# Transformer with gated linear attention, softmax attention, convolution and feed-forward

A Trainium2 kernel in raw Bass, and a series of changes to it. Each change is traced through the code, then its result is given.

The program is built as five instruction queues (`sp`, `pe`, `dve`, `act`, `pool`), in which `do` adds one to the engine's semaphore and returns a token that other queues await through `wait`. Weights stream by DMA through the six slots of `RING`, each with its own semaphore, and a slot is loaded again only after the matmuls that read it. Each of the first two layers normalises `XT` into `HT`, runs gated linear attention, softmax attention, a depthwise convolution and a feed-forward block, and adds their results to `XT` through `residual`. Many products split their operands into an F32R upper part and a remainder, and F32 and F32R views such as `Z` and `ZR` share the same bytes. Matmul results rotate through PSUM banks whose `free` token names the last reader, and `fence` joins the engines between phases.

## The inputs

The reference program's inputs, by name, type and shape:

~~~text
x: float32 [1, 256, 1024]
c: float32 [1, 1024]
ctx: float32 [1, 256, 1024]
c_ctx: float32 [1024]
w_ada: float32 [2, 1024, 6144]
b_ada: float32 [2, 6144]
w_in: float32 [2, 1024, 9760]
q_norm: float32 [2, 128]
k_norm: float32 [2, 128]
w_att_o: float32 [2, 1024, 1024]
gla_w_a2: float32 [2, 2, 16, 512]
gla_b_a: float32 [2, 2, 512]
gla_norm: float32 [2, 256]
w_gla_o: float32 [2, 1024, 1024]
conv_w_dw: float32 [2, 31, 1, 1024]
conv_b_dw: float32 [2, 1024]
conv_ln_g: float32 [2, 1024]
conv_ln_b: float32 [2, 1024]
w_conv_o: float32 [2, 1024, 1024]
w_out: float32 [2, 1024, 1024]
ln1_g: float32 [2, 1024]
ln1_b: float32 [2, 1024]
w_ff_gate: float32 [2, 1024, 2816]
w_ff_up: float32 [2, 1024, 2816]
w_ff_down: float32 [2, 2816, 1024]
ln2_g: float32 [2, 1024]
ln2_b: float32 [2, 1024]
positions_2: int32 [1, 256]
attn_pre_norm_2: float32 [2, 1024]
attn_post_norm_2: float32 [2, 1024]
ffn_pre_norm_2: float32 [2, 1024]
ffn_post_norm_2: float32 [2, 1024]
w_in_2: float32 [2, 1024, 2844]
b_forget_2: float32 [2, 4]
b_nsa_gate_2: float32 [2, 24]
cmp_pos_k_2: float32 [2, 32, 64]
cmp_w1_k_2: float32 [2, 2048, 256]
cmp_w2_k_2: float32 [2, 256, 64]
cmp_pos_v_2: float32 [2, 32, 64]
cmp_w1_v_2: float32 [2, 2048, 256]
cmp_w2_v_2: float32 [2, 256, 64]
w_out_2: float32 [2, 1024, 1024]
w_up_2: float32 [2, 1024, 5632]
conv_w_2: float32 [2, 3, 5632]
conv_b_2: float32 [2, 5632]
w_down_2: float32 [2, 2816, 1024]
~~~

## The kernel

This version passes the check below. Parts that the changes do not touch are left out, as marked.

~~~python
from contextlib import ExitStack
import numpy as np
import concourse.bass as bass
from concourse import mybir
ALU = mybir.AluOpType
ACT = mybir.ActivationFunctionType
AXX = mybir.AxisListType.X
F32 = mybir.dt.float32
F32R = mybir.dt.float32r
BF16 = mybir.dt.bfloat16
I32 = mybir.dt.int32
P = 128
DEPTH = 2
EPS = 1e-6
ALPHA = (2.0 * DEPTH) ** 0.25
NSLOT = 6
NFF = 22
SCALE1 = 128.0 ** -0.5
SCALE2 = 0.125
MASKED = -(2.0 ** 100)
COLS = [
    ("b_ada", 48), ("q_norm", 1), ("k_norm", 1), ("gla_norm", 2), ("conv_b_dw", 8),
# ... lines 23 to 26 left out
COL_AT = {}
# ... lines 28 to 32 left out
NCOL = _at
class Engine:
    def __init__(self, name):
        self.name, self.queue, self.count, self.seen = name, [], 0, {}
        self.sem = None
        self.early = []
    def wait(self, *tokens):
        for t in tokens:
            if t is None:
                continue
            if isinstance(t, list):
                self.wait(*t)
                continue
            sem, value = t
            if self.seen.get(id(sem), 0) < value:
                self.seen[id(sem)] = value
                self.queue.append(lambda e, sem=sem, value=value: e.wait_ge(sem, value))
    def do(self, make, *tokens):
        self.wait(*tokens)
        self.count += 1
        self.queue.append(lambda e: make(e).then_inc(self.sem, 1))
        return (self.sem, self.count)
    def quiet(self, make, *tokens):
        self.wait(*tokens)
        self.queue.append(make)
    def dma(self, out, in_, sem, *tokens):
        self.wait(*tokens)
        self.queue.append(lambda e: e.dma_start(out, in_).then_inc(sem, 16))
    def at(self, place, instructions):
        self.early.append((place, instructions))
    def whole(self):
        found, at = [], 0
        for place, instructions in self.early:
            found += self.queue[at:place] + instructions
            at = place
        return found + self.queue[at:]
    def now(self):
        return (self.sem, self.count)
class Bank:
    def __init__(self, ap):
        self.ap, self.free = ap, None
def bc(ap, axis, n):
    a = ap.unsqueeze(axis)
    shape = list(a.shape)
    shape[axis] = n
    return a.to_broadcast(shape)
def program(nc, A, out):
    with ExitStack() as ctx:
        def sb(name, shape, dt=F32):
            return ctx.enter_context(nc.sbuf_tensor(name, shape, dt))
        def sem(name):
            return ctx.enter_context(nc.semaphore(name))
# ... lines 85 to 91 left out
        def placed(name, shape):
            at = (nc.sbuf_base + 31) // 32 * 32
            return sb(name, shape), at
        def over(name, shape, at):
            return nc.alloc_sbuf_tensor_at(name, shape, F32R, offset=at)
        XT = sb("XT", [P, 8, 512])
        HT, at_ht = placed("HT", [P, 8, 512])
        MG, at_mg = placed("MG", [P, 8, 512])
        MGF = MG[:, :, :].rearrange("p a b -> p (a b)")
        RING, at_ring = placed("RING", [P, NSLOT, 1024])
        AR, at_ar = placed("AR", [P, 20480])
        CM = sb("CM", [P, 8, P])
        Z, at_z = placed("Z", [P, 7168])
        CG = Z[:, 0:5120]
        LGX = Z[:, 5120:7168].rearrange("p (k n) -> p k n", k=4)
        RINGL = over("RINGL", [P, NSLOT, 1024], at_ring)
        HTR = over("HTR", [P, 8, 512], at_ht)
        HTH = over("HTH", [P, 8, 512], at_z)
        ZR = over("ZR", [P, 7168], at_z)
        WH1 = over("WH1", [P, 3, 1024], at_z + 4 * 4096)
        MGR = over("MGR", [P, 8, 512], at_mg)
# ... lines 113 to 115 left out
        ARR = over("ARR", [P, 20480], at_ar)
        ROPE = sb("ROPE", [P, 2, 256])
        COL = sb("COL", [P, NCOL + 2])
        MOD = sb("MOD", [P, 2, 48, 2])
        WA, at_wa = placed("WA", [P, 2, 512])
        WAR = over("WAR", [P, 2, 512], at_wa)
        CVW = sb("CVW", [P, 248])
        SM = sb("SM", [P, 320])
        ROWS = sb("ROWS", [2, 1024])
        RS, at_rs = placed("RS", [P, 3, 512])
        RSR = over("RSR", [P, 3, 512], at_rs)
        banks = [Bank(ctx.enter_context(nc.psum_tensor(f"PS{i}", [P, 512], F32))) for i in range(8)]
        turn = [0]
        in_turn = [6]
        def ps():
            b = banks[turn[0] % in_turn[0]]
            turn[0] += 1
            return b
        ONES, M1024, M256, M128, IDENT, R1, R2, ZERO = (CM[:, i, :] for i in range(8))
        def mm(out_, lhsT, rhs, start, stop, *tokens):
            pe.quiet(lambda e: e.matmul(out_, lhsT, rhs, start=start, stop=stop), *tokens)
        def mmt(out_, lhsT, rhs, start, stop, *tokens):
            return pe.do(lambda e: e.matmul(out_, lhsT, rhs, start=start, stop=stop), *tokens)
        def transpose(out_, in_, n, *tokens):
            return pe.do(lambda e: e.transpose(out_, in_, IDENT[0:n, 0:n]), *tokens)
        def tt(eng, out_, a, b, op, *tokens):
            return eng.do(lambda e: e.tensor_tensor(out_, a, b, op), *tokens)
        def ts(eng, out_, a, s1, s2, op0, op1, *tokens):
            if op1 is None:
                return eng.do(lambda e: e.tensor_scalar(out_, a, s1, None, op0), *tokens)
            return eng.do(lambda e: e.tensor_scalar(out_, a, s1, s2, op0, op1), *tokens)
        def stt(out_, a, s, b, op0, op1, *tokens):
            return dve.do(lambda e: e.scalar_tensor_tensor(out=out_, in0=a, scalar=s, in1=b, op0=op0, op1=op1),
                          *tokens)
        def copy(out_, a, *tokens):
            return dve.do(lambda e: e.tensor_copy(out_, a), *tokens)
        def recip(out_, a, *tokens):
            return dve.do(lambda e: e.reciprocal(out_, a), *tokens)
        def rmax(out_, a, *tokens):
            return dve.do(lambda e: e.tensor_reduce(out_, a, AXX, ALU.max), *tokens)
        def af(out_, a, f, *tokens, bias=0.0, scale=1.0, total=None):
            if total is not None:
                return act.do(lambda e: e.activation(out_, a, f, bias=bias, scale=scale, accum_out=total), *tokens)
            return act.do(lambda e: e.activation(out_, a, f, bias=bias, scale=scale), *tokens)
        def fence(hold_pe=True):
            now = [e.now() for e in (pe, dve, act, pool) if e.count]
            for e in (pe, dve, act, pool):
                if e is not pe or hold_pe:
                    e.wait(now)
            return now
        def col(name, l, i=0, rows=P):
            c = COL_AT[name, l] + i
            return COL[0:rows, c:c + 1]
# ... lines 169 to 173 left out
        def used_up(i):
            slot_free[i], slot_place[i] = pe.now(), len(act.queue)
        def load(src, width=1024):
            i = nload[0] % NSLOT
            nload[0] += 1
            sp_place[0] = max(sp_place[0], slot_place[i])
            slot_uses[i] += 1
            sp.dma(RING[:, i, 0:width], src, slot_sem[i], slot_free[i])
            return i, (slot_sem[i], 16 * slot_uses[i])
        def blocks(name, l, ct, kt_total=8):
            n = (kt_total + 7) // 8
            found = []
            for j in range(n):
                k = min(8, kt_total - 8 * j)
                i, t = load(A[name][l, ct, :, 8 * j * P:(8 * j + k) * P], k * P)
                found.append((i, t, 8 * j, k))
            return found
        side = [None]
        def beside(n):
            for _ in range(n if side[0] is not None else 0):
                if next(side[0], 0) == 0:
                    side[0] = None
                    break
# ... lines 197 to 199 left out
        def split_phase(ring):
            uppers.update(ring=ring, n=ring.shape[1], floor=len(act.queue), marks=[], free={}, first=split_at[0])
        def split(slot, t, width):
# ... lines 203 to 205 left out
            j = k % uppers["n"]
            uppers["marks"].append(len(act.queue))
            place = max(uppers["marks"][max(0, k - 2)] if k else uppers["floor"], sp_place[0])
            ring, free = uppers["ring"], uppers["free"].get(j)
            wait = [lambda e, t=t: e.wait_ge(*t)] + ([lambda e, f=free: e.wait_ge(*f)] if free else [])
            act.at(place, wait + [lambda e: e.activation(ring[:, j, 0:width], RING[:, slot, 0:width], ACT.Copy)
                                  .then_inc(s_wh, 1)])
            pool.wait((s_wh, n + 1))
            pool.queue.append(lambda e: e.tensor_tensor(RINGL[:, slot, 0:width], RING[:, slot, 0:width],
                                                        ring[:, j, 0:width], ALU.subtract).then_inc(s_wl, 1))
            return j, (s_wl, n + 1)
        def project(name, l, ct, src, cols, kt_total=8, width=P, after=None):
            b = ps()
            n = cols.stop - cols.start
            pe.wait(b.free, after)
            for i, t, k0, k in blocks(name, l, ct, kt_total):
                if isinstance(src, (tuple, list)):
                    u, t = split(i, t, k * P)
                    w_up, w_lo = uppers["ring"][:, u, :], RINGL[:, i, :]
                    pe.wait(t)
                    for j in range(k):
                        kt = k0 + j
                        pe.wait(src[2][kt])
                        c = slice(j * P, j * P + width)
                        o = b.ap[0:width, 0:n]
                        mm(o, w_up[:, c], src[0](kt, cols), kt == 0, False)
                        mm(o, w_up[:, c], src[1](kt, cols), False, False)
                        (mmt if j == k - 1 else mm)(o, w_lo[:, c], src[0](kt, cols), False, kt == kt_total - 1)
                    uppers["free"][u] = pe.now()
                else:
                    pe.wait(t)
                    for j in range(k):
                        kt = k0 + j
                        (mmt if j == k - 1 else mm)(
                            b.ap[0:width, 0:n], RING[:, i, j * P:j * P + width], src[:, kt, cols],
                            kt == 0, kt == kt_total - 1)
                used_up(i)
            return b, pe.now()
        def project_tok(name, l, g, tiles, width, per, emit, src=None):
            bs = [ps() for _ in tiles]
            pe.wait([b.free for b in bs])
            for q in range(8 // per):
                i, t = load(A[name][l, g * (8 // per) + q, :, 0:per * width], per * width)
# ... lines 249 to 251 left out
                pe.wait(t)
                for b, tile in zip(bs, tiles):
                    for j in range(per):
                        kt = per * q + j
                        x, w = slice(tile * P, tile * P + P), slice(j * width, (j + 1) * width)
                        o = b.ap[:, 0:width]
                        last = mmt if j == per - 1 else mm
                        if src is None:
                            last(o, HT[:, kt, x], RING[:, i, w], kt == 0, kt == 7)
                        else:
                            w_up, w_lo = uppers["ring"][:, u, w], RINGL[:, i, w]
# ... lines 263 to 268 left out
            tok = pe.now()
            for n, b in enumerate(bs):
                b.free = emit(n, b, tok)
        def of(t, at=0, n=512):
            if len(t.shape) == 3:
                return lambda k, c: t[:, k, c]
            return lambda k, c: t[:, at + n * k + c.start:at + n * k + c.stop]
        def among(*tiles):
            return lambda k, c: tiles[k][:, c]
        def part(full, upper, lower, k, cols, *tokens):
            t = act.do(lambda e: e.activation(upper(k, cols), full(k, cols), ACT.Copy), *tokens)
            return dve.do(lambda e: e.tensor_tensor(lower(k, cols), full(k, cols), upper(k, cols), ALU.subtract), t)
        def parts(full, upper, lower, cols, *tokens):
            return upper, lower, [part(full, upper, lower, k, cols, *tokens) for k in range(8)]
        nconst = [0]
        def const(dst, src):
            sp.dma(dst, src, s_const)
            nconst[0] += 16
        const(CM[:, :, :], A["cm"])
        const(COL[:, :], A["cols"])
        const(XT[:, :, 0:256], A["x"])
        const(XT[:, :, 256:512], A["ctx"])
        const(CG[:, :], A["cg"])
        const(ROPE[:, :, :], A["rope1"])
        const(SM[:, 0:16], A["cc"])
        for e in (pe, dve, act, pool):
            e.wait((s_const, nconst[0]))
        late = []
        def reload(dst, src, *tokens):
            late.append((sem(f"s_late{len(late)}"), 16))
            sp_place[0] = len(act.queue)
            sp.dma(dst, src, late[-1][0], *tokens)
            return late[-1]
        XA, CA = slice(0, 256), slice(256, 512)
        BOTH = slice(0, 512)
        def silu_of(eng_out, in_, *tokens):
            return af(eng_out, in_, ACT.Silu, *tokens)
        SC = SM[:, 16:32].rearrange("p (k n) -> p k n", n=2)
        t_sc = silu_of(SC, SM[:, 0:16].rearrange("p (n k) -> p k n", n=2))
        def over_features(src, nk, mean, n, *tokens):
            b = ps()
            pe.wait(b.free, *tokens)
            for kt in range(nk):
                (mmt if kt == nk - 1 else mm)(b.ap[:, 0:n], mean, src(kt), kt == 0, kt == nk - 1)
            return b, pe.now()
        def rstd_of(b, t, n, i, *tokens):
            r = RS[:, i, 0:n]
            b.free = af(r, b.ap[:, 0:n], ACT.Sqrt, t, dve.now(), *tokens, bias=COL[:, NCOL:NCOL + 1])
            return r, recip(r, r, b.free)
        def center_scale(src, dst, sq, cols, t_in):
            n = cols.stop - cols.start
            b, t = over_features(lambda k: src[:, k, cols], 8, M1024, n, t_in)
            fill(1)
            b2 = ps()
            pe.wait(b2.free)
            for h in range(2):
                ks = slice(4 * h, 4 * h + 4)
                t1 = tt(dve, dst[:, ks, cols], src[:, ks, cols], bc(b.ap[:, 0:n], 1, 4), ALU.subtract, t)
                t2 = af(sq[:, ks, 0:n], dst[:, ks, cols], ACT.Square, t1)
                pe.wait(t2)
                for k in range(4 * h, 4 * h + 4):
                    (mmt if k % 4 == 3 else mm)(b2.ap[:, 0:n], M1024, sq[:, k, 0:n], k == 0, k == 7)
            b.free = t1
            t3 = pe.now()
            fill(1)
            r, t3 = rstd_of(b2, t3, n, 0)
            out_t = []
            for h in range(2):
                ks = slice(4 * h, 4 * h + 4)
                out_t.append(tt(dve, dst[:, ks, cols], dst[:, ks, cols], bc(r, 1, 4), ALU.mult, t3))
            return out_t
        def modulate(l, cols, shift, scale, upper):
            sq = AR[:, 0:4096].rearrange("p (k n) -> p k n", k=8)
            ts_ = center_scale(XT, HT, sq, cols, None)
            toks = []
            for k in range(8):
                for s, c in ((0, XA), (1, CA)):
                    if c.start >= cols.start and c.stop <= cols.stop:
                        t = af(HT[:, k, c], HT[:, k, c], ACT.Identity, ts_[k // 4],
                               bias=MOD[:, l, 8 * shift + k, s:s + 1], scale=MOD[:, l, 8 * scale + k, s:s + 1])
                toks.append(part(of(HT), upper, of(HTR), k, cols, t))
            return upper, of(HTR), toks
        def post(cols, g, b, l, t_in):
            sq = AR[:, 0:4096].rearrange("p (k n) -> p k n", k=8)
            ts_ = center_scale(XT, XT, sq, cols, t_in)
            for k in range(8):
                af(XT[:, k, cols], XT[:, k, cols], ACT.Identity, ts_[k // 4],
                   bias=col(b, l, k), scale=col(g, l, k))
            return act.now()
        def residual(l, name, ct, src, cols, kt_total, gate, tmp, after):
            n = cols.stop - cols.start
            b, t = project(name, l, ct, src, cols, kt_total, after=after)
            for s, c in ((0, XA), (1, CA)):
                if c.start < cols.stop:
                    w = slice(c.start - cols.start, c.stop - cols.start)
                    t1 = af(tmp[:, w], b.ap[:, w], ACT.Copy, t, dve.now(),
                            scale=MOD[:, l, 8 * gate + ct, s:s + 1])
            b.free = t1
            return stt(XT[:, ct, cols], XT[:, ct, cols], ALPHA, tmp[:, 0:n], ALU.mult, ALU.add, t1)
        def pipe(stages, n):
            for i in range(n + len(stages) - 1):
                for s, stage in enumerate(stages):
                    if 0 <= i - s < n:
                        stage(i - s)
        def ada(l, lo, hi):
            for g in range(2 * lo, 2 * hi):
                row_out()
                row_over()
                b = banks[6 + g % 2]
                pe.wait(b.free, t_sc)
                for q in range(4):
                    i, t = load(A["w_ada"][l, 4 * g + q, :, :])
                    pe.wait(t)
                    for j in range(2):
                        kt = 2 * q + j
                        (mmt if j else mm)(b.ap[0:2, :], SC[:, kt, :], RING[:, i, 512 * j:512 * j + 512],
                                           kt == 0, kt == 7)
                    used_up(i)
                rows_in.append((l, g, b, pe.now()))
                yield
        def row_out():
            if rows_in:
                l, g, b, t = rows_in.pop(0)
                b.free = af(ROW[g % 2], b.ap[0:2, :], ACT.Copy, t, row_free[g % 2])
                rows_out.append((l, g, b.free))
        def row_over():
            while len(rows_out) > (1 if rows_in or side_pe[0] is not None else 0):
# ... lines 396 to 403 left out
                m = MOD[:, l, 4 * g:4 * g + 4, :]
                b.free = tt(dve, m, v, bc(COL[:, c:c + 4], 2, 2), ALU.add, t)
                if g // 2 in (1, 4):
                    ts(dve, m, m, 1.0, None, ALU.add, None, b.free)
        rows_in, rows_out, side_pe = [], [], [None]
        def fill(n):
            for _ in range(n):
                if side_pe[0] is not None and next(side_pe[0], 0) == 0:
                    side_pe[0] = None
        def fill_all():
            fill(100)
            while rows_in or rows_out:
                row_out()
                row_over()
        ROW = [ROWS[:, 0:512], ROWS[:, 512:1024]]
        row_free = [None, None]
        def view(a, n, m, src=None):
            return (AR if src is None else src)[:, a:a + n * m].rearrange("p (k n) -> p k n", k=n)
        OG = view(0, 8, 512)
        QG = view(4096, 4, 512)
        KG = view(6144, 4, 512)
        VG = view(8192, 4, 1024)
        LGS = [LGX, view(12288, 4, 512)]
        ST = view(14336, 8, 256)
        KGT = view(16384, 2, 512)
        GLRT = AR[:, 17408:17920]
        XE = view(17920, 8, 128)
        QSTB = [view(18944, 2, 256), view(3584, 2, 256, MGF)]
        ATB = [view(19456 + 512 * i, 2, 256) for i in range(2)]
        EX = [view(1792 * i, 14, 128, MGF) for i in range(2)]
        KW = view(0, 4, 512, MGF)
        GT = MGF[:, 3584:4096]
        LM = CG[:, 0:896].rearrange("p (k n) -> p k n", k=7)
        DIAG2 = CG[:, 896:1024]
        CF = ZR[:, 1024:2816]
        CB = ZR[:, 2816:4608]
        SUMS = [ZR[:, 4608 + 128 * i:4736 + 128 * i] for i in range(4)]
        LU = [ARR[:, 16384 + 512 * i:16896 + 512 * i].rearrange("p (k n) -> p k n", k=4) for i in range(2)]
        LL = [ZR[:, 5120:7168].rearrange("p (k n) -> p k n", k=4),
              ARR[:, 12288:14336].rearrange("p (k n) -> p k n", k=4)]
        EXS, EXP = (ZR[:, 4608 + 128 * i:4736 + 128 * i].bitcast(F32) for i in (2, 3))
        QT = view(4096, 8, 512)
        KT = view(12288, 2, 512)
        VT = view(13312, 4, 256)
        PT = [view(14336 + 1024 * i, 4, 256) for i in range(3)]
        SQ = [AR[:, 17408 + 512 * i:17920 + 512 * i] for i in range(6)]
        def exact(*tokens):
            af(ZR[:, 1024:5120], CG[:, 1024:5120], ACT.Copy, *tokens)
        def gla_projections(l, qcols):
            def keep(dst, scale=1.0):
                def f(b, t):
                    b.free = af(dst, b.ap[:, 0:dst.shape[-1]], ACT.Copy, t, scale=scale)
                return f
            b = ps()
            pe.wait(b.free)
            i, t = load(A["w_glr"][l], 256)
            H = hp[0]
            u, t = split(i, t, 256)
            pe.wait(t, H[2])
            for kt in range(8):
                w = slice(kt * 32, kt * 32 + 32)
                mm(b.ap[0:32, :], uppers["ring"][:, u, w], H[0](kt, BOTH), kt == 0, False)
                mm(b.ap[0:32, :], uppers["ring"][:, u, w], H[1](kt, BOTH), False, False)
                (mmt if kt == 7 else mm)(b.ap[0:32, :], RINGL[:, i, w], H[0](kt, BOTH), False, kt == 7)
            used_up(i)
            uppers["free"][u] = pe.now()
            b.free = af(GLRT[0:32, :], b.ap[0:32, :], ACT.Copy, pe.now())
            dve.do(lambda e: e.memset(GLRT[32:33, :], 1.0))
            t_glr = [act.now(), dve.now()]
            for ct in range(4):
                keep(KG[:, ct, :])(*project("w_kg", l, ct, H, BOTH))
            t_kg = act.now()
            for g in range(2):
                def emit(n, b, tok, g=g):
                    return af(VG[:, n, g * 512:g * 512 + 512], b.ap[:, :], ACT.Copy, tok)
                project_tok("w_vg", l, g, range(4), 512, 2, emit, H)
                gla_gates(1 - g, t_glr)
            for tile in range(2):
                b = ps()
                pe.wait(b.free, t_kg)
                for h in range(4):
                    transpose(b.ap[:, h * P:h * P + P], KG[:, h, 256 + tile * P:384 + tile * P], P)
                b.free = af(KGT[:, tile, :], b.ap[:, :], ACT.Copy, pe.now())
            for ct in range(4):
                keep(QG[:, ct, qcols], SCALE1)(*project("w_qg", l, ct, H, qcols))
        def gla_gates(seq, t_in):
            LG = LGS[seq]
            for tile in range(2):
                for d in range(2):
                    b = ps()
                    q = 256 * seq + 128 * tile
                    t = mmt(b.ap[:, :], GLRT[0:33, q:q + 128], WA[0:33, d, :], True, True,
                            b.free, t_in, t_wa[0])
                    t1 = af(GT, b.ap[:, :], ACT.Abs, t, dve.now())
                    t2 = af(GT, GT, ACT.Exp, t1, scale=-1.0)
                    t3 = af(GT, GT, ACT.Ln, t2, bias=1.0)
                    b.free = stt(LG[:, 2 * tile + d, :], b.ap[:, :], 0.0, GT, ALU.min, ALU.subtract, t3)
        def gla_states():
            LG = LGS[1]
            for d in range(2):
                for tile in range(2):
                    b = ps()
                    far = tile == (0 if d == 0 else 1)
                    mmt(b.ap[:, :], (EXS, EXP)[d], LG[:, 2 * tile + d, :], True, not far, b.free, dve.now())
                    if far:
                        mmt(b.ap[:, :], ONES, LG[:, 2 * (1 - tile) + d, :], False, True)
                    w = KW[:, 2 * d + tile, :]
                    b.free = af(w, b.ap[:, :], ACT.Exp, pe.now(), scale=1.0 / 16)
                    tt(dve, w, w, KGT[:, tile, :], ALU.mult, act.now())
            fill(2)
            for h in range(4):
                b = ps()
                pe.wait(b.free, dve.now())
                for d in range(2):
                    for tile in range(2):
                        mmt(b.ap[:, d * 256:d * 256 + 256], KW[:, 2 * d + tile, h * P:h * P + P],
                            VG[:, 2 + tile, h * 256:h * 256 + 256], tile == 0, tile == 1)
                b.free = af(ST[:, 2 * h:2 * h + 2, :], b.ap[:, :].rearrange("p (d n) -> p d n", d=2),
                            ACT.Copy, pe.now())
        def gla_outputs(l, seq, states):
            c0 = 256 * seq
            LG = LGS[seq]
            lt, lu_free = {}, [None, None]
            def log_parts(h):
                c = slice(h * P, h * P + P)
                t = af(LU[h % 2], LG[:, :, c], ACT.Copy, dve.now() if h == 0 else None, lu_free[h % 2])
                lt[h] = [tt(dve, LL[seq][:, :, c], LG[:, :, c], LU[h % 2], ALU.subtract, t)]
            log_parts(0)
            lt[0].append(act.now())
            def weights(h):
                at = ATB[h % 2]
                QST = QSTB[h % 2]
                tx = []
                for tile in range(2):
                    b = ps()
                    pe.wait(b.free, lt[h])
                    for n, m in enumerate(SUMS):
                        g = 2 * tile + n % 2
                        mm(b.ap[:, n * P:n * P + P], LU[h % 2][:, g, :], m, True, False)
                        mmt(b.ap[:, n * P:n * P + P], LL[seq][:, g, h * P:h * P + P], m, False, True)
                    b.free = af(XE[:, 4 * tile:4 * tile + 4, :], b.ap[:, :].rearrange("p (k n) -> p k n", k=4),
                                ACT.Exp, pe.now(), xe_free[0], scale=1.0 / 16)
                tx = act.now()
                t0 = copy(SM[:, 32:33], XE[:, 0, 127:128], tx)
                t0 = copy(SM[:, 33:34], XE[:, 5, 0:1], tx)
                for tile in range(2):
                    q = QG[:, h, c0 + tile * P:c0 + tile * P + P]
                    k = KG[:, h, c0 + tile * P:c0 + tile * P + P]
                    tt(dve, XE[:, 4 * tile:4 * tile + 2, :], XE[:, 4 * tile:4 * tile + 2, :], bc(q, 1, 2),
                       ALU.mult, t0)
                    tt(dve, XE[:, 4 * tile + 2:4 * tile + 4, :], XE[:, 4 * tile + 2:4 * tile + 4, :],
                       bc(k, 1, 2), ALU.mult, t0)
                t_xe = dve.now()
                if states:
# ... lines 558 to 562 left out
            def cross(h):
                at = ATB[h % 2]
                b = ps()
                mm(b.ap[:, 0:128], XE[:, 2, :], XE[:, 4, :], True, True, b.free, t_cross[0])
                xe_free[0] = mmt(b.ap[:, 128:256], XE[:, 7, :], XE[:, 1, :], True, True)
                copy(at[:, 0, 128:256], b.ap[:, 0:128], pe.now(), at_free[h % 2])
                b.free = copy(at[:, 1, 0:128], b.ap[:, 128:256])
            def levels(u):
# ... lines 571 to 575 left out
                ex = EX[tile]
                head = slice(h * P, h * P + P)
                for c in range(4):
                    n = 448
                    b = ps()
                    pe.wait(b.free)
                    for g, m in enumerate((CF, CB)):
                        m = m[:, c * n:c * n + n]
                        mm(b.ap[:, 0:n], LU[h % 2][:, 2 * tile + g, :], m, g == 0, False)
                        (mmt if g else mm)(b.ap[:, 0:n], LL[seq][:, 2 * tile + g, head], m, False, g == 1)
                    flat = MGF[:, 1792 * tile + c * n:1792 * tile + c * n + n]
                    b.free = af(flat, b.ap[:, 0:n], ACT.Exp, pe.now(), ex_free[tile], scale=1.0 / 16)
                    if c == 1:
# ... lines 589 to 595 left out
            def grams(u):
# ... lines 597 to 603 left out
                b1, b2 = ps(), ps()
                pe.wait(b1.free, b2.free, gram_in[tile])
                for n in range(4):
                    (mmt if n == 3 else mm)(b1.ap[:, n * P:n * P + P], ex[:, 7 + n, :], ex[:, n, :], True, True)
# ... lines 608 to 618 left out
            def outputs(u):
                if u % 2:
                    values(u // 2)
            def values(h):
                at = ATB[h % 2]
                QST = QSTB[h % 2]
# ... lines 625 to 654 left out
        def att_projections(l, qcols):
            H = hp[0]
# ... lines 657 to 659 left out
            def raw(i):
                name, ct, dst, cols, _ = items[i]
                n = cols.stop
                b, t = project(name, l, ct, H, cols)
                t = af(dst, b.ap[:, 0:n], ACT.Copy, t)
                b.free = t
                done["raw", i] = af(SQ[i % 3][:, 0:n], dst, ACT.Square, t, done.get(("norm", i - 3)))
            def norm(i):
                _, _, dst, cols, g = items[i]
                n = cols.stop
                b, t = over_features(lambda k: SQ[i % 3][:, 0:n], 1, M128, n, done["raw", i])
                done["norm", i] = t
                r, t = rstd_of(b, t, n, i % 3)
                done["scaled", i] = stt(dst, dst, col(g, l), r, ALU.mult, ALU.mult, t)
# ... lines 674 to 682 left out
            def emit(n, b, tok):
                return af(VT[:, n, :], b.ap[:, 0:256], ACT.Copy, tok)
            project_tok("w_v", l, 0, range(4), 256, 4, emit, H)
        def attend(q0, k0, nk):
            n = nk * P
            MXC, NMC, DEN, REC = (SM[:, 64 + 16 * i:80 + 16 * i] for i in range(4))
            done = {}
            t_in = [dve.now(), act.now()]
            def weigh(u):
# ... lines 692 to 701 left out
                done["exp", u] = t
            def scale(u):
                c = slice(u, u + 1)
                pq = SQ[u % 5][:, 0:n]
                t = recip(REC[:, c], DEN[:, c], done["exp", u])
                done["weighed", u] = ts(dve, pq, pq, REC[:, c], None, ALU.mult, None, t)
# ... lines 708 to 760 left out
        YP = AR[:, 8192:12768].rearrange("p (k s n) -> p k s n", k=8, s=2)
        ZC = view(12800, 8, 512)
        CSQ = view(8192, 8, 512)
# ... lines 764 to 785 left out
        def taps(l, cols):
            ns = cols.stop // 256
            last = {}
            for cts in ((0, 1), (2, 3), (4, 5, 6, 7)):
                for tap in range(31):
                    for ct in cts:
# ... lines 792 to 794 left out
                        if tap == 0:
                            last[ct] = ts(dve, z, y, w, col("conv_b_dw", l, ct), ALU.mult, ALU.add, t_y[ct], t_cv[0])
                        else:
                            last[ct] = stt(z, y, w, z, ALU.mult, ALU.add, last[ct])
                        yield
        def conv_norm(l, cols):
            n = cols.stop
            t_in = dve.now()
            yield
            b, t = over_features(lambda k: ZC[:, k, cols], 8, M1024, n, t_in)
            t2 = []
            for k in range(0, 8, 2):
                ks = slice(k, k + 2)
                b.free = tt(dve, ZC[:, ks, cols], ZC[:, ks, cols], bc(b.ap[:, 0:n], 1, 2), ALU.subtract, t)
                t2.append(af(CSQ[:, ks, cols], ZC[:, ks, cols], ACT.Square, b.free))
            yield
            b, t = over_features(lambda k: CSQ[:, k, cols], 8, M1024, n, t2)
            yield
            r, tr = rstd_of(b, t, n, 0)
            for k in range(8):
                t1 = tt(dve, ZC[:, k, cols], ZC[:, k, cols], r, ALU.mult, tr)
                t1 = af(ZC[:, k, cols], ZC[:, k, cols], ACT.Silu, t1,
                        bias=col("conv_ln_b", l, k), scale=col("conv_ln_g", l, k))
                cp[2].append(part(of(ZC), *cp[0:2], k, cols, t1, t))
                if k % 4 == 3:
                    yield
        cp = [of(ARR, 8192), of(ARR, 12800), []]
        FF = view(0, NFF, 512)
        def ffn(l, cols):
            n = cols.stop
            tmp = [AR[:, 12288 + 512 * i:12288 + 512 * i + n] for i in range(3)]
            used = [dve.now()] * 3
            free = [ARR[:, 11264 + 512 * i:11776 + 512 * i] for i in (0, 1, 5, 6, 7, 8, 9, 12, 13, 14, 15, 16, 17)]
            free += [MGR[:, k, :] for k in range(8)] + [RSR[:, 1, :]]
            ffp = among(*free), of(ARR), []
            for j in range(NFF):
                bg, tg = project("w_ff_gate", l, j, hp[0], cols)
# ... lines 832 to 835 left out
                if j:
                    ffp[2].append(part(of(FF), *ffp[0:2], j - 1, cols, ff_t))
                ff_t = bu.free
            ffp[2].append(part(of(FF), *ffp[0:2], NFF - 1, cols, ff_t))
            for ct in range(8):
                residual(l, "w_ff_down", ct, ffp, cols, NFF, 5, AR[:, 16384 + 512 * (ct % 2):16896 + 512 * (ct % 2)],
                         dve.now() if ct == 0 else None)
        def tables(now):
# ... lines 844 to 855 left out
            for n, shift in ((1, 0.0), (0, 0.25)):
                t = ts(dve, k, ang, 1.0 / (2.0 * np.pi), shift, ALU.mult, ALU.add, t_a, t)
                yield
                t = ts(dve, k, k, big, None, ALU.add, None, t)
                yield
                t = ts(dve, k, k, -big, None, ALU.add, None, t)
                yield
                t = stt(r, k, -c1, ang, ALU.mult, ALU.add, t)
                yield
                t = stt(r, k, -c2, r, ALU.mult, ALU.add, t)
                yield
                t = stt(r, k, -c3, r, ALU.mult, ALU.add, t)
                yield
                t = ts(dve, r, r, float(2.0 * np.pi * shift), 3.1415925, ALU.add, ALU.min, t)
                yield
                t = ts(dve, r, r, -3.1415925, None, ALU.max, None, t)
                t = af(ROPE[:, n, :], r, ACT.Sin, t)
                yield
        t_wa, t_cv, hp = [None], [None], [None]
        t_cg = None
        side_pe[0] = ada(0, 0, 2)
        fill_all()
        for l in range(DEPTH):
            last = l == DEPTH - 1
            cols = XA if last else BOTH
            now = [e.now() for e in (pe, dve, act, pool)]
            t_wa[0] = reload(WA[0:33, :, :], A["wa"][l], now)
            t_cv[0] = reload(CVW[:, :], A["cvw"][l], now)
            if l == 0:
                exact()
                split_phase(WH0)
                hp[0] = modulate(l, BOTH, 0, 1, of(ARR))
                side_pe[0] = ada(l, 2, 6)
            gla_projections(l, cols)
            t = pe.now()
            for k in range(8):
                tt(pool, HT[:, k, :], ARR[:, 512 * k:512 * k + 512], HTR[:, k, :], ALU.add, t)
            fence(False)
            pe.wait(dve.now())
            for e in (pe, dve):
                e.wait(t_cg)
            gla_states()
            fence()
            if not last:
                gla_outputs(l, 1, False)
                fence()
            fill(1)
            gla_outputs(l, 0, True)
            fence(False)
            split_phase(WH1)
            hp[0] = parts(of(HT), of(HTH), of(HTR), BOTH)
            fill(1)
            att_projections(l, cols)
            fill(1)
            fence(False)
            if not last:
                attend(256, 256, 2)
                fill(1)
                fence(False)
            attend(0, 0, 4)
            fence(False)
            free = [ARR[:, a:a + 512] for a in (16896, 18432, 18944, 19456, 19968)]
            free += [RSR[:, 1, :], RSR[:, 2, :], WAR[:, 0, :]]
            qp = among(*free), of(ARR, 4096), []
            side[0] = taps(l, cols)
            glu(l, cols, qp)
# ... lines 922 to 930 left out
            fence()
            mp = parts(of(MG), of(HTR), of(MGR), cols)
            for ct in range(8):
                residual(l, "w_out", ct, mp, cols, 8, 2, AR[:, 16384 + 512 * (ct % 2):16896 + 512 * (ct % 2)], None)
# ... lines 935 to 940 left out
            if last:
                side[0] = tables([e.now() for e in (pe, dve, act, pool)])
            ffn(l, cols)
            beside(1000)
            now = fence()
            t_cg = reload(CG, A["cg"], now) if not last else reload(CG[:, 0:3072], A["cg2"], now)
            post(cols, "ln2_g", "ln2_b", l, None)
            if not last:
                fence()
                fill_all()
                exact(t_cg)
                split_phase(WH0)
                hp[0] = modulate(l + 1, BOTH, 0, 1, of(ARR))
        in_turn[0] = 8
        X = slice(0, 256)
        QK = view(0, 16, 256)
        VX = AR[:, 4096:5632].rearrange("p (t h n) -> p t h n", t=2, h=6)
        TK = AR[:, 7168:8192].rearrange("p (a g n) -> p a g n", a=2, g=2)
        XW = AR[:, 8192:9152].rearrange("p (a k g n) -> p a k g n", a=2, k=16, g=2)
        HID = AR[:, 9152:9272].rearrange("p (a j n) -> p a j n", a=2, j=2)
        KCMP = AR[:, 9280:9296]
        VC = AR[0:15, 9296:9424]
        W2 = AR[:, 9600:9984].rearrange("p (j n) -> p j n", j=2)
        MIX = view(10240, 8, 256)
        PB = [AR[:, 12288 + 384 * i:12672 + 384 * i] for i in range(4)]
        PQ = [AR[:, 13824 + 384 * i:14208 + 384 * i] for i in range(4)]
        GQ = AR[:, 15360:15408].rearrange("p (t n) -> p t n", t=2)
        PC = AR[:, 15424:15664].rearrange("p (u q n) -> p u q n", u=8, q=2)
        PCT = AR[0:15, 15872:17920].rearrange("p (u n) -> p u n", u=8)
        TB = [AR[:, 17920 + 512 * i:18432 + 512 * i] for i in range(4)]
        CT8 = AR[0:4, 20224:20480]
        CNT = CG[:, 0:384]
        C01 = CG[:, 384:414].rearrange("p (q n) -> p q n", q=2)
        BNG = CG[:, 416:464].rearrange("p (l n) -> p l n", l=2)
        TRI = CG[:, 2176:2304]
        POSE = CG[:, 2320:2384].rearrange("p (l a k) -> p l a k", l=2, a=2)
        BFG = CG[:, 2400:2408].rearrange("p (l h) -> p l h", l=2)
        CBF = CG[:, 2560:3072].bitcast(BF16)
        IDB, MQ = CBF[:, 0:128], CBF[:, 128:512]
        DQ, CQM = CBF[:, 512:896], CBF[:, 896:1024]
        LFT = SM[:, 272:296].rearrange("p (a t h) -> p a t h", a=3, t=2)
        MX, NMX, DN, RC = (SM[:, 32 + 48 * i:80 + 48 * i].rearrange("p (u q) -> p u q", q=2) for i in range(4))
        CM_ = [SM[:, 224 + 16 * i:240 + 16 * i].rearrange("p (u q) -> p u q", q=2) for i in range(3)]
# ... lines 984 to 1003 left out
            def raw(i):
                b, t = project("w_in2", l, i, hp[0], X)
                b.free = done[i] = qk_t[i] = af(QK[:, i, :], b.ap[:, 0:256], ACT.Copy, t)
# ... lines 1007 to 1092 left out
        ONE = (True, True)
        UNITS = [("fox", h % 2, h // 2, 2 + h // 2, h // 2, h // 2, None, ONE) for h in range(4)]
# ... lines 1095 to 1099 left out
        def attention2(compressing):
            done = {}
            def weigh(u):
# ... lines 1103 to 1125 left out
                done["exp", u] = t
            def scale(u):
                kind, par, q, k, v, o, br, _ = UNITS[u]
                pq = PQ[u % 4]
# ... lines 1130 to 1275 left out
        sp.dma(out, XT[:, :, X], s_out, dve.now())
        sp.queue.append(lambda e: e.wait_ge(s_out, 16))
        sp.wait(late, [e.now() for e in (pe, dve, act, pool) if e.count])
        sp.wait([(slot_sem[i], 16 * slot_uses[i]) for i in range(NSLOT)])
        block = ctx.enter_context(nc.Block())
        def run(queue, e):
            for f in queue.whole():
                f(e)
        @block.sync
        def _(e):
            run(sp, e)
        @block.tensor
        def _(e):
            run(pe, e)
        @block.vector
        def _(e):
            run(dve, e)
        @block.scalar
        def _(e):
            run(act, e)
        @block.gpsimd
        def _(e):
            run(pool, e)
# ... lines 1299 to 1344 left out
    def count(o):
        ok = o >= 0
        return (ok & (o <= 128)).astype(f) + (ok & (o % 4 == 0)) + (ok & (o % 16 == 0))
# ... lines 1348 to 1366 left out
def by_features(w):
    n, k, c = w.shape
    return np.ascontiguousarray(
        w.reshape(n, k // 128, 128, c // 128, 128).transpose(0, 3, 2, 1, 4)).reshape(n, c // 128, 128, k)
def by_tokens(w, width, per):
    n, k, c = w.shape
    return np.ascontiguousarray(
        w.reshape(n, 8 // per, per, 128, c // width, width).transpose(0, 4, 1, 3, 2, 5)
    ).reshape(n, c // width * (8 // per), 128, per * width)
def narrow(w):
    n, k, c = w.shape
    return np.ascontiguousarray(w.reshape(n, 8, 128, c).transpose(0, 2, 1, 3)).reshape(n, 128, 8 * c)
def columns(v):
    return v.reshape(-1, 128).T
# ... lines 1381 to 1442 left out
def kernel(**inputs):
# ... lines 1444 to 1449 left out
    for name, a in arrays.items():
        args[name[:-3]] = nc.dram_tensor(name, a.shape, mybir.dt.from_np(a.dtype), kind="ExternalInput").ap()
    out = nc.dram_tensor("out", (128, 8, 256), F32, kind="ExternalOutput").ap()
# ... lines 1453 to 1457 left out
~~~

## The check

Each version is built for the chip and then run in the instruction-level simulator with its race detector on. The run must end, and the outputs must be finite and agree with the reference within bounds. A version can fail by a data race (a PSUM bank conflict among them), a semaphore race, a deadlock, NaN or inf, wrong values, a read of memory that it has not written, or a refusal by the build. The simulator fills memory that was never written with NaN and refuses most reads of bytes that still belong to an earlier tile.

## Change 1, to the kernel above

This one passes the check and is taken as given; some later changes start from it.

~~~diff
--- before.py
+++ after.py
@@ -281,15 +281,12 @@
         def parts(full, upper, lower, cols, *tokens):
             return upper, lower, [part(full, upper, lower, k, cols, *tokens) for k in range(8)]
         nconst = [0]
-        def const(dst, src):
-            sp.dma(dst, src, s_const)
+        s_more, s_last = sem("s_more"), sem("s_last")
+        def const(dst, src, s=s_const):
+            sp.dma(dst, src, s)
             nconst[0] += 16
         const(CM[:, :, :], A["cm"])
         const(COL[:, :], A["cols"])
-        const(XT[:, :, 0:256], A["x"])
-        const(XT[:, :, 256:512], A["ctx"])
-        const(CG[:, :], A["cg"])
-        const(ROPE[:, :, :], A["rope1"])
         const(SM[:, 0:16], A["cc"])
         for e in (pe, dve, act, pool):
             e.wait((s_const, nconst[0]))
@@ -333,9 +330,8 @@
             fill(1)
             r, t3 = rstd_of(b2, t3, n, 0)
             out_t = []
-            for h in range(2):
-                ks = slice(4 * h, 4 * h + 4)
-                out_t.append(tt(dve, dst[:, ks, cols], dst[:, ks, cols], bc(r, 1, 4), ALU.mult, t3))
+            for k in range(8):
+                out_t.append(tt(dve, dst[:, k, cols], dst[:, k, cols], r, ALU.mult, t3))
             return out_t
         def modulate(l, cols, shift, scale, upper):
             sq = AR[:, 0:4096].rearrange("p (k n) -> p k n", k=8)
@@ -344,7 +340,7 @@
             for k in range(8):
                 for s, c in ((0, XA), (1, CA)):
                     if c.start >= cols.start and c.stop <= cols.stop:
-                        t = af(HT[:, k, c], HT[:, k, c], ACT.Identity, ts_[k // 4],
+                        t = af(HT[:, k, c], HT[:, k, c], ACT.Identity, ts_[k],
                                bias=MOD[:, l, 8 * shift + k, s:s + 1], scale=MOD[:, l, 8 * scale + k, s:s + 1])
                 toks.append(part(of(HT), upper, of(HTR), k, cols, t))
             return upper, of(HTR), toks
@@ -352,7 +348,7 @@
             sq = AR[:, 0:4096].rearrange("p (k n) -> p k n", k=8)
             ts_ = center_scale(XT, XT, sq, cols, t_in)
             for k in range(8):
-                af(XT[:, k, cols], XT[:, k, cols], ACT.Identity, ts_[k // 4],
+                af(XT[:, k, cols], XT[:, k, cols], ACT.Identity, ts_[k],
                    bias=col(b, l, k), scale=col(g, l, k))
             return act.now()
         def residual(l, name, ct, src, cols, kt_total, gate, tmp, after):
@@ -488,16 +484,22 @@
                 keep(QG[:, ct, qcols], SCALE1)(*project("w_qg", l, ct, H, qcols))
         def gla_gates(seq, t_in):
             LG = LGS[seq]
+            g2 = (MGF[:, 3072:3584], GT)
             for tile in range(2):
+                bs, ts_ = [], []
                 for d in range(2):
                     b = ps()
                     q = 256 * seq + 128 * tile
                     t = mmt(b.ap[:, :], GLRT[0:33, q:q + 128], WA[0:33, d, :], True, True,
                             b.free, t_in, t_wa[0])
-                    t1 = af(GT, b.ap[:, :], ACT.Abs, t, dve.now())
-                    t2 = af(GT, GT, ACT.Exp, t1, scale=-1.0)
-                    t3 = af(GT, GT, ACT.Ln, t2, bias=1.0)
-                    b.free = stt(LG[:, 2 * tile + d, :], b.ap[:, :], 0.0, GT, ALU.min, ALU.subtract, t3)
+                    bs.append(b)
+                    ts_.append(af(g2[d], b.ap[:, :], ACT.Abs, t, g_free[d]))
+                for f, kw in ((ACT.Exp, dict(scale=-1.0)), (ACT.Ln, dict(bias=1.0))):
+                    ts_ = [af(g2[d], g2[d], f, ts_[d], **kw) for d in range(2)]
+                for d, b in enumerate(bs):
+                    b.free = g_free[d] = stt(LG[:, 2 * tile + d, :], b.ap[:, :], 0.0, g2[d], ALU.min,
+                                             ALU.subtract, ts_[d])
+        g_free = [None, None]
         def gla_states():
             LG = LGS[1]
             for d in range(2):
@@ -874,7 +876,15 @@
         t_wa, t_cv, hp = [None], [None], [None]
         t_cg = None
         side_pe[0] = ada(0, 0, 2)
+        fill(3)
+        nconst[0] = 0
+        const(XT[:, :, 0:256], A["x"], s_more)
+        const(XT[:, :, 256:512], A["ctx"], s_more)
         fill_all()
+        for e in (pe, dve, act, pool):
+            e.wait((s_more, nconst[0]))
+        const(CG[:, :], A["cg"], s_last)
+        const(ROPE[:, :, :], A["rope1"], s_last)
         for l in range(DEPTH):
             last = l == DEPTH - 1
             cols = XA if last else BOTH
@@ -882,19 +892,21 @@
             t_wa[0] = reload(WA[0:33, :, :], A["wa"][l], now)
             t_cv[0] = reload(CVW[:, :], A["cvw"][l], now)
             if l == 0:
-                exact()
                 split_phase(WH0)
                 hp[0] = modulate(l, BOTH, 0, 1, of(ARR))
+                for e in (pe, dve, act, pool):
+                    e.wait((s_last, 32))
+                exact()
                 side_pe[0] = ada(l, 2, 6)
             gla_projections(l, cols)
-            t = pe.now()
-            for k in range(8):
-                tt(pool, HT[:, k, :], ARR[:, 512 * k:512 * k + 512], HTR[:, k, :], ALU.add, t)
+            t_ht = pe.now()
             fence(False)
             pe.wait(dve.now())
             for e in (pe, dve):
                 e.wait(t_cg)
             gla_states()
+            for k in range(8):
+                tt(pool, HT[:, k, :], ARR[:, 512 * k:512 * k + 512], HTR[:, k, :], ALU.add, t_ht)
             fence()
             if not last:
                 gla_outputs(l, 1, False)
~~~

## Change 2, on top of change 1

~~~diff
--- before.py
+++ after.py
@@ -318,13 +318,13 @@
             fill(1)
             b2 = ps()
             pe.wait(b2.free)
-            for h in range(2):
-                ks = slice(4 * h, 4 * h + 4)
-                t1 = tt(dve, dst[:, ks, cols], src[:, ks, cols], bc(b.ap[:, 0:n], 1, 4), ALU.subtract, t)
+            for h in range(4):
+                ks = slice(2 * h, 2 * h + 2)
+                t1 = tt(dve, dst[:, ks, cols], src[:, ks, cols], bc(b.ap[:, 0:n], 1, 2), ALU.subtract, t)
                 t2 = af(sq[:, ks, 0:n], dst[:, ks, cols], ACT.Square, t1)
                 pe.wait(t2)
-                for k in range(4 * h, 4 * h + 4):
-                    (mmt if k % 4 == 3 else mm)(b2.ap[:, 0:n], M1024, sq[:, k, 0:n], k == 0, k == 7)
+                for k in range(2 * h, 2 * h + 2):
+                    (mmt if k % 2 else mm)(b2.ap[:, 0:n], M1024, sq[:, k, 0:n], k == 0, k == 7)
             b.free = t1
             t3 = pe.now()
             fill(1)
~~~

The change makes the subtract, square and accumulate loop of `center_scale` run over four pairs of blocks in place of two groups of four. Two things are to be checked: whether every matmul into `b2` waits for the `Square` of its pair, with one start and one stop over the eight blocks, and whether `b.free` names the last subtraction that reads `b`.

Pass `h` takes `ks = slice(2 * h, 2 * h + 2)`: one subtraction of two blocks on `dve`, then one `Square` on `act` that waits on its `t1` and writes `sq[:, ks, 0:n]`. `pe.wait(t2)` then precedes the matmuls for `k = 2h` and `2h + 1`. Over four passes `k` runs 0 to 7 once each, start is true at 0 only and stop at 7 only, and no `fill` stands between them. The odd `k` use `mmt`, so `t3 = pe.now()` names the matmul of block 7. The Trainium skill ("TensorE: Matmul & The Clock Gate") states that matmuls complete in program order, so `t3` covers all eight.

`b` is read by the four subtractions, and `bc(b.ap[:, 0:n], 1, 2)` gives the two-block shape of `src[:, ks, cols]`. `b.free = t1` stands after the loop, so it holds the fourth subtraction's token. A later count on the in-order `dve` queue covers the first three. `b2` is another bank, since `ps()` moves on by one of six, so accumulation and subtraction never share a bank.

Verdict: it passes the check.

Result: the version passed the check.

## Change 3, on top of change 2

~~~diff
--- before.py
+++ after.py
@@ -340,7 +340,7 @@
             for k in range(8):
                 for s, c in ((0, XA), (1, CA)):
                     if c.start >= cols.start and c.stop <= cols.stop:
-                        t = af(HT[:, k, c], HT[:, k, c], ACT.Identity, ts_[k],
+                        t = af(HT[:, k, c], HT[:, k, c], ACT.Identity, ts_[k // 4],
                                bias=MOD[:, l, 8 * shift + k, s:s + 1], scale=MOD[:, l, 8 * scale + k, s:s + 1])
                 toks.append(part(of(HT), upper, of(HTR), k, cols, t))
             return upper, of(HTR), toks
@@ -348,7 +348,7 @@
             sq = AR[:, 0:4096].rearrange("p (k n) -> p k n", k=8)
             ts_ = center_scale(XT, XT, sq, cols, t_in)
             for k in range(8):
-                af(XT[:, k, cols], XT[:, k, cols], ACT.Identity, ts_[k],
+                af(XT[:, k, cols], XT[:, k, cols], ACT.Identity, ts_[k // 4],
                    bias=col(b, l, k), scale=col(g, l, k))
             return act.now()
         def residual(l, name, ct, src, cols, kt_total, gate, tmp, after):
~~~

The change indexes the tokens returned by `center_scale` with `k // 4` in place of `k`, in both `modulate` and `post`. Two things are to be checked: whether `ts_[k // 4]` is a token no earlier than the multiply that writes `HT[:, k, cols]`, and whether in `post` it is no earlier than the multiply that writes `XT[:, k, cols]`.

In the version it starts from, `center_scale` ends with `for k in range(8)`, and each multiply on `dve` appends its own token. With the multiply of block 0 at count `m`, block `k` is done at `m + k`. In `modulate`, `ts_[k // 4]` yields `ts_[0]`, count `m`, for blocks 0 to 3, and `ts_[1]`, count `m + 1`, for blocks 4 to 7. Block 0 needs `m` and gets it; block 1 needs `m + 1` and gets `m`.

Before block 1, `act` runs two `Identity` instructions and the copy of `part` for block 0. The copy waits on `act` itself, and the subtraction that follows it belongs to `dve`. So no wait raises what `act` knows of `dve` beyond `m`, and the `Identity` that reads `HT[:, 1, XA]` races with the multiply writing that block.

`post` has the same shortfall for blocks 1 to 7 of `XT`. It is first queued later in the layer, whereas layer 0 enters `modulate` right after `split_phase(WH0)`, so the race on `HT` comes first.

Verdict: it fails with a data race.

Result: the version failed with a data race.

~~~text
RaceCondition: Single-core race (core 0)
READ(HT) without proper synchronization with prior op WRITE(HT) which is DVE instruction #13, but this READ is only synchronized with DVE instructions through #12.
Prior Instruction I-18804 : DVE TensorTensor out=[dt.float32@HT_set+512:[[4096, 128], [1, 512]]] in=[dt.float32@HT_set+512:[[4096, 128], [1, 512]], dt.float32@RS_set:[[1536, 128], [1, 512]]] op=AluOpType.mult  update:S[s_dve]++1
Current Instruction I-23962 : ACT Activation out=[dt.float32@HT_set+512:[[4096, 128], [1, 256]]] in=[dt.float32@HT_set+512:[[4096, 128], [1, 256]], dt.float32@MOD_set+2:[[192, 128], [1, 1]], dt.float32@MOD_set+18:[[192, 128], [1, 1]], 0] func=ActivationFunctionType.Identity  update:S[s_act]++1
~~~

## Change 4, to the kernel above

~~~diff
--- before.py
+++ after.py
@@ -441,7 +441,7 @@
         LU = [ARR[:, 16384 + 512 * i:16896 + 512 * i].rearrange("p (k n) -> p k n", k=4) for i in range(2)]
         LL = [ZR[:, 5120:7168].rearrange("p (k n) -> p k n", k=4),
               ARR[:, 12288:14336].rearrange("p (k n) -> p k n", k=4)]
-        EXS, EXP = (ZR[:, 4608 + 128 * i:4736 + 128 * i].bitcast(F32) for i in (2, 3))
+        EXS, EXP = (CG[:, 4608 + 128 * i:4736 + 128 * i] for i in (2, 3))
         QT = view(4096, 8, 512)
         KT = view(12288, 2, 512)
         VT = view(13312, 4, 256)
~~~

The change defines `EXS` and `EXP` as slices of `CG` in place of slices of `ZR` bitcast to F32. Two things are to be checked: whether the `CG` slices name the same bytes, type and shape as the `ZR` slices they replace, and whether the matmuls in `gla_states` that read them stay ordered after the writes of `exact()` and the load of `CG`.

`CG` is `Z[:, 0:5120]`, so the new slices are `Z` columns 4864:4992 and 4992:5120, F32 and 128 wide. `ZR` is placed by `over` at the same `at_z`, with the same four-byte columns, and the old slices were bitcast to F32. Bytes, type and shape agree.

The load of `CG` is covered by the wait on `s_const`, 7 × 16 = 112. `exact()` is queued on `act` ahead of `modulate`, and `pe.wait(t2)` in `center_scale` awaits a later `act` count. The matmuls in `gla_states` are therefore ordered after both writes.

What decides is the tensor named. `exact()` writes `ZR[:, 1024:5120]`, so columns 4864 to 5120 belong to `ZR` from then on, and no printed line before `gla_states` of layer 0 writes them again through `Z`. The first matmul there, `d` = 0 and `tile` = 0, reads `EXS` through `Z`, and the simulator refuses bytes owned by another tensor. A chip would not be harmed: the address and the contents are the same under either name.

Verdict: it reads memory that it has not written, or goes out of bounds.

Result: the version read memory that it had not written, or went out of bounds.

~~~text
RuntimeError: Attempt to read data for sbuf tensor Z (id: 12) accessed memory that's potentially conflicting with
  - ZR_52 (line 96, 
~~~

## Change 5, on top of change 1

~~~diff
--- before.py
+++ after.py
@@ -281,7 +281,7 @@
         def parts(full, upper, lower, cols, *tokens):
             return upper, lower, [part(full, upper, lower, k, cols, *tokens) for k in range(8)]
         nconst = [0]
-        s_more, s_last = sem("s_more"), sem("s_last")
+        s_more = sem("s_more")
         def const(dst, src, s=s_const):
             sp.dma(dst, src, s)
             nconst[0] += 16
@@ -876,15 +876,15 @@
         t_wa, t_cv, hp = [None], [None], [None]
         t_cg = None
         side_pe[0] = ada(0, 0, 2)
-        fill(3)
+        fill(1)
         nconst[0] = 0
         const(XT[:, :, 0:256], A["x"], s_more)
         const(XT[:, :, 256:512], A["ctx"], s_more)
+        const(CG[:, :], A["cg"], s_more)
+        const(ROPE[:, :, :], A["rope1"], s_more)
         fill_all()
         for e in (pe, dve, act, pool):
             e.wait((s_more, nconst[0]))
-        const(CG[:, :], A["cg"], s_last)
-        const(ROPE[:, :, :], A["rope1"], s_last)
         for l in range(DEPTH):
             last = l == DEPTH - 1
             cols = XA if last else BOTH
@@ -892,11 +892,9 @@
             t_wa[0] = reload(WA[0:33, :, :], A["wa"][l], now)
             t_cv[0] = reload(CVW[:, :], A["cvw"][l], now)
             if l == 0:
+                exact()
                 split_phase(WH0)
                 hp[0] = modulate(l, BOTH, 0, 1, of(ARR))
-                for e in (pe, dve, act, pool):
-                    e.wait((s_last, 32))
-                exact()
                 side_pe[0] = ada(l, 2, 6)
             gla_projections(l, cols)
             t_ht = pe.now()
~~~

The change loads `CG` and `ROPE` on `s_more` with `XT` after one `fill`, drops `s_last` and calls `exact()` before `modulate`. Two things are to be checked: whether the value awaited on `s_more` counts all four loads, so that `exact()` reads a complete `CG`, and whether the loads queued between `fill(1)` and `fill_all()` let the remaining `ada` loads on `sp` proceed.

After `nconst[0] = 0`, four `const` calls put `XT` twice, `CG` and `ROPE` on `s_more`, each adding 16. `nconst[0]` is 64 when `pe`, `dve`, `act` and `pool` wait on it. Sixty-four is all that these loads can add, so the wait passes only with every one of them complete. `exact()` comes later on `act` and thus reads a loaded `CG`, and no remaining line uses `s_last`. `pe` awaits later `act` counts in `center_scale`, which orders its reads of `ZR` behind `exact()`.

`ada(0, 0, 2)` makes four steps of four ring loads. `fill(1)` queues the first four, into slots 0 to 3, then `sp` issues the four constants, which carry no token, and the other twelve ring loads follow from `fill_all()`. The first of these to use a slot again is the seventh ring load, into slot 0. It waits for the matmuls of the first step's first load. Those need `t_sc` and that slot's own semaphore, and the wait of `pe` on `s_more` is queued after all of `fill_all()`. So no circle closes on `sp`.

Verdict: it passes the check.

Result: the version passed the check.
